# A change to a kernel

A Trainium2 kernel in raw Bass. Each change is traced through the code before it is run; then its result is given, and at the end why.

## The inputs

From the reference program:

~~~python
D_MODEL = 1024
BATCH = 1
SEQ = 256
DEPTH = 2
CHUNK = 64
N_A_LAYERS = DEPTH // 2
N_B_LAYERS = DEPTH - N_A_LAYERS
MIX_WIDTH = D_MODEL
MEM_TOKENS = 256
MEM_HEADS = 4
MEM_WIDTH = D_MODEL // 4
MEM_HEAD_DIM = MEM_WIDTH // MEM_HEADS
A_WIDTH = MIX_WIDTH - MEM_WIDTH
A_HEADS = 4
A_HEAD_DIM = A_WIDTH // A_HEADS
A_CONV = 4
B_HEAD_DIM = 64
B_HEADS = A_WIDTH // B_HEAD_DIM
B_WIDTH = B_HEADS * B_HEAD_DIM
BAND_CHUNKS = 9
BAND = BAND_CHUNKS * CHUNK
KV_PAD = BAND - CHUNK
MAX_REL = 128
REL_SIZE = MAX_REL + CHUNK
D_FF = ((8 * D_MODEL // 3 + 127) // 128) * 128
FFN_CONV = 3
A_IN = 4 * A_WIDTH + 2 * A_HEADS + MEM_WIDTH
B_IN = B_WIDTH + MEM_WIDTH
EPS = 1e-6
GRID_W = 64
CTX_LEN = 256
NA_HEADS = 8
NA_HEAD_DIM = 64
NA_WIDTH = NA_HEADS * NA_HEAD_DIM
NA_KH = 8
NA_KW = 16
HG_HEADS = 4
HG_KEY_DIM = 128
HG_VAL_DIM = 128
HG_KEY = HG_HEADS * HG_KEY_DIM
HG_VAL = HG_HEADS * HG_VAL_DIM
HG_CHUNK = 32
D_FF_2 = 2816
CONV_W = 3
N_EVEN = (DEPTH + 1) // 2
N_ODD = DEPTH // 2
def setup_inputs(seed=0):
    out = dict(first_inputs(seed))
    for name, value in second_inputs(seed + 1).items():
        if name != "x":
            out[name + "_2"] = value
    return out
def setup_inputs(seed=0):
    import zlib
    import numpy as np
    out = dict(_drawn_inputs(seed))
    spreads = {}
    factors = {'a_conv_b': 6.293,
     'ffn_conv_b': 3.687,
     'norm_mix_w_2': 4.556,
     'norm_ffn_w_2': 5.873,
     'na_rpb_2': 8.0,
     'hg_lb_logits_2': 8.0,
     'hg_norm_w_2': 8.0,
     'od_conv_b_2': 64.0,
     'ffn_conv_b_2': 8.0,
     'final_norm_w_2': 8.228}
    for name, (base, spread) in spreads.items():
        noise = np.random.default_rng([zlib.crc32(name.encode()), seed]).standard_normal(out[name].shape)
        drawn = base * np.exp(spread * noise) if base else spread * noise
        out[name] = __import__('jax').numpy.asarray(drawn.astype(out[name].dtype))
    for name, factor in factors.items():
        out[name] = (out[name] * factor).astype(out[name].dtype)
    return out
~~~

## The kernel

This version passes the check below. Parts that the changes do not touch are left out, as marked.

~~~python
import concourse.bass as bass
from concourse import mybir
from contextlib import ExitStack
FP = mybir.dt.float32
FR = mybir.dt.float32r
U32 = mybir.dt.uint32
ACT = mybir.ActivationFunctionType
ALU = mybir.AluOpType
AXX = mybir.AxisListType.X
P = 128
D = 1024
KB = D // P
T = 256
EPS = 1e-6
FF = 2816
NI = FF // 256
RING = 3
# ... lines 18 to 20 left out
HGH = 4
CH = 32
NCH = T // CH
STREAM = [
    ("mk0", 1, "fm", "ctx"), ("mv0", 1, "tm", "ctx"), ("mk1", 1, "fm", "ctx"), ("mv1", 1, "tm", "ctx"),
    ("a_qk", 6, "fm", "lat"), ("a_v", 3, "tm", "lat"), ("a_o", 3, "fm", "lat"), ("a_qm", 1, "fm", "lat"),
    ("ada_a", 8, "ada", None), ("a_out", 4, "fm", "mix"), ("ffn0", 3 * NI, "ffn", "lat"),
    ("kv_k", 3, "fm", "lat"), ("kv_v", 3, "tm", "lat"), ("b_q", 3, "fm", "lat"), ("b_qm", 1, "fm", "lat"),
    ("ada_b", 16, "ada", None), ("b_out", 4, "fm", "mix"), ("ffn1", 3 * NI, "ffn", "lat"),
    ("e_ff", 2, "fm2", "both"), ("e_fb", 2, "fm2", "both"), ("e_hi", 2, "tm2", "both"),
    ("e_hq", 2, "fm", "lat"), ("e_hg", 2, "fm", "lat"), ("ada_h", 24, "ada", None),
    ("e_nq", 2, "fm", "lat"), ("e_nk", 2, "fm2", "both"), ("e_nv", 2, "tm2", "both"),
# ... lines 33 to 35 left out
class Job:
    def __init__(self, unit, kind, half, src, number, banked):
        self.unit, self.kind, self.half, self.src = unit, kind, half, src
        self.number, self.banked = number, banked
def plan():
    jobs, unit, number, banked, last, ada, seen = {}, 0, 0, 0, [], {}, 0
    for name, units, kind, src in STREAM:
        out = []
        if kind == "ada":
            ada[name] = seen
            seen += units
        for u in range(units):
            for half in range(2 if kind.endswith("2") else 1):
                fills = kind != "ada" and not (kind == "ffn" and ffn_kind(u) == "down")
                out.append(Job(unit + u, kind, half, src, number, banked if fills else None))
                number += 1
                banked += fills
            last.append(number)
        jobs[name] = out
        unit += units
    return jobs, unit, last, ada
def ffn_kind(u):
    if u < 2:
# ... lines 59 to 65 stand in the diff
               ("fin_w2", 8), ("a_conv", 60), ("a_head", 6), ("ffn_conv", 4 * NI * 8), ("od_conv", 32),
               ("ada_b", 96), ("hg_lb", 16), ("hg_w", 4), ("cc", 16), ("gate_b", 8)]:
    VECS[_n] = (_at, _w)
    _at += _w
# ... lines 70 to 76 stand in the diff
HCONS = {"m_f": (0, T), "m_b": (T, T), "scan_f": (512, 512), "scan_b": (1024, 512)}
def build(nc, io, out):
    JN = JOBS
    with ExitStack() as ctx:
# ... lines 81 to 84 left out
        raw = [sb(f"raw{i}", [P, 2048]) for i in range(RING)]
        whi = [sb(f"whi{i}", [P, 2048], FR) for i in range(RING)]
        wlo = [sb(f"wlo{i}", [P, 2048], FR) for i in range(RING)]
# ... lines 88 to 99 left out
        lb = sb("lb", [P, 4, 2, HGH])
# ... lines 101 to 103 left out
        sc_hl = sb("sc_hl", [P, KB, 4], FR)
        mod = sb("mod", [P, 2, 48, 2])
# ... lines 106 to 108 left out
        def area(at, *shape):
            n = 1
            for s in shape:
                n *= s
            assert at + n <= arena_floats, (at, n)
            a = arena[:, at:at + n]
            if len(shape) == 1:
                return a
            if len(shape) == 2:
                return a.rearrange("p (a b) -> p a b", b=shape[1])
            return a.rearrange("p (a b c) -> p a b c", b=shape[1], c=shape[2])
# ... lines 120 to 157 left out
        hf = [area(0, HGH, 512), area(2048, HGH, 512)]
        hv = area(4096, 4, 512)
        hq = area(6144, HGH, T)
        hg = area(7168, HGH, T)
# ... lines 162 to 179 left out
        def vc(name, c=0, n=1):
            at = VECS[name][0] + c
            return vec[:, at:at + n]
        def cn(name):
            if name in HCONS:
                return idle(*HCONS[name])
            at, w = CONS[name]
            return con[:, at:at + w]
        def psum(name):
            return ctx.enter_context(nc.psum_tensor(name, [P, 512], FP))
        L = [psum("L0"), psum("L1")]
        Dn = [psum(f"D{i}") for i in range(4)]
# ... lines 192 to 197 stand in the diff
                        t=bufs[1], q=q[pr:pr + 64, h // 2, qb * P:qb * P + P], k=k(slice(pr, pr + 64), h // 2, w))
        def memory_tiles(layer, q):
            return [tile(h, qb, q, lambda p, c, w: mkv[p, layer, 0, c * T:c * T + w], T,
                         [mkv[:, layer, 1, kb * 256 + h * 64:kb * 256 + h * 64 + 64] for kb in range(2)],
# ... lines 202 to 213 left out
        raw_full = [sem(f"raw_full{i}") for i in range(RING)]
        unit_hi, unit_lo = sem("unit_hi"), sem("unit_lo")
        job_done, job_evac = sem("job_done"), sem("job_evac")
# ... lines 217 to 223 stand in the diff
            "ml_post", "ml_rv", "ml_rs", "ml_h", "mix_hi_done", "mix_lo_done", "ffn_act", "hdh_done", "hdl_done", "down_done",
            "at_sc", "at_max", "at_exp", "at_nrm", "at_tp", "at_pt", "at_o", "bias_ready", "hgf_sig", "hgq_silu",
            "lb_in", "lb_exp", "hg_fg", "hg_g", "hg_b", "hg_bd", "hg_e", "hg_kd", "hg_att", "hg_kdt",
            "hg_am", "hg_u", "hg_st", "hg_o", "hg_sq", "hg_ss", "hg_rv", "hg_rs", "hg_h", "od_h")}
        MIX = {"ml": 2, "memA": 4, "B": 12, "hg": 16, "na": 20, "od": 24}
# ... lines 229 to 232 left out
        def evacuated(name):
            j = JOBS[name][0]
            return j.banked
        def finished(name):
            return JOBS[name][-1].number + 1
        block = ctx.enter_context(nc.Block())
        @block.sync
        def _(sp):
            for v in range(RING):
                sp.dma_start(raw[v][:], io["units"][v]).then_inc(raw_full[v], 16)
            whole = NU // RING
            with sp.Fori(1, whole) as g:
                for r in range(RING):
                    sp.wait_ge(unit_lo, RING * g + (r + 1 - RING))
                    sp.dma_start(raw[r][:], io["units"][bass.ds(RING * g + r, 1)].rearrange("a p n -> (a p) n")) \
                        .then_inc(raw_full[r], 16)
            for v in range(whole * RING, NU):
                sp.wait_ge(unit_lo, v - RING + 1)
                sp.dma_start(raw[v % RING][:], io["units"][v]).then_inc(raw_full[v % RING], 16)
            for k in range(KB):
                sp.wait_ge(R["t_done"], KB * N_FINAL + k + 1)
# ... lines 254 to 256 left out
        def _(gp):
            def windows(ap, pattern):
                return bass.AP(tensor=ap.tensor, offset=ap.offset, ap=pattern)
            def lo(j):
# ... lines 261 to 263 left out
                nc.gpsimd.tensor_tensor(wlo[v % RING][:], raw[v % RING][:], whi[v % RING][:].bitcast(FP),
                                        ALU.subtract).then_inc(unit_lo, 1)
            nc.gpsimd.memset(ones[:], 1.0).then_inc(R["ones_set"], 1)
            gp.wait_ge(ld["con"], 16)
            for h in range(MH):
                gp.wait_ge(R["ml_e"], h + 1)
                for c in (0, T):
                    nc.gpsimd.tensor_tensor(m_e[:, c:c + P], m_e[:, c:c + P], cn("causal"), ALU.mult) \
                        .then_inc(R["ml_mask"], 1)
                for j in JOBS["ada_a"][2 * h:2 * h + 2]:
                    lo(j)
            gp.wait_ge(R["rs_done"], 3)
# ... lines 276 to 281 left out
            for j in JOBS["ada_b"]:
# ... lines 283 to 287 left out
            for j in JOBS["ada_h"]:
# ... lines 289 to 291 left out
                for h in range(8):
                    gp.dma_start(nbias[64 - 64 * half:128 - 64 * half, 6 * h:6 * h + 6, :],
                                 windows(io["nax"][h, 1 - half, 0:64], [[1, 64], [127, 6], [1, 64]])) \
                        .then_inc(ld["nbias"], 16)
# ... lines 296 to 309 stand in the diff
                for n, j in enumerate(JOBS[name]):
                    upto(j.unit + 2)
                    if after:
                        act.wait_ge(job_evac, j.banked + 1)
                        after(n, j)
            def square(src, i):
                A.activation(sq[:, 2 * i:2 * i + 2, :], src[:, 2 * i:2 * i + 2, :], ACT.Square) \
                    .then_inc(R["sq_done"], 1)
            def root():
                stats[0] += 1
                act.wait_ge(R["rv_done"], stats[0])
                A.activation(rs[:], var[:], ACT.Sqrt).then_inc(R["rs_done"], 1)
# ... lines 322 to 326 left out
            def apply(shift=None, col=0, before=None):
                base = KB * applied[0]
                applied[0] += 1
                if before:
                    act.wait_ge(job_done, before)
                for k in range(KB):
                    act.wait_ge(R["t_done"], base + k + 1)
                    dst = h_hi[:, k, col:col + T]
                    if shift is None:
                        A.activation(dst, t[:, k, :], ACT.Copy).then_inc(R["h_hi_done"], 1)
                    else:
                        A.activation(dst, t[:, k, :], ACT.Identity, bias=shift(k)).then_inc(R["h_hi_done"], 1)
            def ffn_parts(n):
                return lambda i: (R["x_ready"], 4 * n + i + 1)
            def attention(tl, t0, g0, ahead=False):
                n = len(tl)
                for i in range(n + 5):
                    if i < n:
# ... lines 345 to 348 left out
                        A.activation(a["p"][g % 3][:, 0:a["w"]], SB_[g % 3][:, 0:a["w"]], ACT.Exp,
                                     bias=small[g % 3][:, 0:1], accum_out=small[g % 3][:, 1:2]) \
                            .then_inc(R["at_exp"], 1)
                    if 0 <= i - 2 < n:
# ... lines 353 to 356 left out
                        A.activation(a["t"][g % 2][:, 0:a["w"]], PT_[g % 2][:, 0:a["w"]], ACT.Copy) \
                            .then_inc(R["at_pt"], 1)
                    if i >= 4 and (i - 4) % 4 == 3:
                        gg = (i - 4) // 4
                        act.wait_ge(R["at_o"], t0 + i - 3)
# ... lines 362 to 367 stand in the diff
                def wh(r, i):
                    s = (u0 + r) % RING
                    act.wait_ge(raw_full[s], i * 16 + 16 * ((u0 + r) // RING + 1))
                    act.wait_ge(job_done, i * 3 + (j0 + r - RING + 1))
                    A.activation(whi[s][:], raw[s][:], ACT.Copy).then_inc(unit_hi, 1)
                def gate(i):
                    act.wait_ge(job_evac, i * 2 + (b0 + 1))
                    A.activation(f_s, f_y, func).then_inc(R["ffn_act"], 1)
                def hidden(i, down):
                    act.wait_ge(job_evac, i * 2 + (b0 + 2))
                    if down is not None:
                        act.wait_ge(job_done, down)
                    A.activation(hd_hi[:], f_h, ACT.Copy).then_inc(R["hdh_done"], 1)
                upto(u0 + 2)
                gate(0)
                upto(u0 + 3)
                hidden(0, None)
                upto(u0 + 4)
                gate(1)
                upto(u0 + 5)
                upto(u0 + 6)
# ... lines 389 to 395 left out
                made[0] = u0 + 3 * (NI - 1) + 1
                i = NI - 1
                upto(u0 + 3 * i + 1)
                gate(i)
                upto(u0 + 3 * i + 2)
                upto(u0 + 3 * i + 3)
# ... lines 402 to 408 left out
            A.activation(h_hi[:, :, T:512], t[:], ACT.Copy).then_inc(R["ctx_hi"], 1)
# ... lines 410 to 414 left out
            A.activation(sc[:].rearrange("p k n -> p (k n)"), vc("cc", 0, 16), ACT.Silu).then_inc(R["cc_ready"], 1)
            act.wait_ge(R["cc_ready"], 1)
            A.activation(sc_hl[:, :, 0:2], sc[:], ACT.Copy).then_inc(R["sc_hi"], 1)
# ... lines 418 to 423 left out
            def q_silu(n, j):
                dst = (aq if n < 3 else ak)[:, 2 * (n % 3):2 * (n % 3) + 2, :]
                A.activation(dst, m_y[n % 2], ACT.Silu).then_inc(R["q_silu"], 1)
            def o_sig(n, j):
                dst = ao[:, 2 * n:2 * n + 2, :]
                A.activation(dst, dst, ACT.Sigmoid).then_inc(R["o_sig"], 1)
            jobs("a_qk", q_silu)
            act.wait_ge(R["gate_in"], 1)
            A.activation(g_row[0:4, 2, :], g_row[0:4, 2, :], ACT.Exp).then_inc(R["gate_e"], 1)
            act.wait_ge(R["gate_e"], 1)
            A.activation(g_row[0:4, 2, :], g_row[0:4, 2, :], ACT.Ln, bias=1.0).then_inc(R["gate_l"], 1)
            jobs("a_v")
            act.wait_ge(R["row_ready"], 1)
            A.activation(g_row[0:4, 5, :], g_row[0:4, 5, :], ACT.Exp, scale=-1.0).then_inc(R["em_exp"], 1)
            jobs("a_o", o_sig)
            jobs("a_qm")
            for h in range(MH + 1):
                if h < MH:
# ... lines 442 to 444 left out
                    A.activation(m_e, m_arg, ACT.Exp).then_inc(R["ml_e"], 1)
                if h:
                    _, _, pr = pieces(h - 1)
                    act.wait_ge(R["ml_num"], h)
                    if h > 1:
                        act.wait_ge(R["ml_ss"], h - 1)
                    A.activation(m_sq[:, 0, :], Dn[2][:, 0:T], ACT.Square).then_inc(R["ml_sq"], 1)
# ... lines 452 to 457 stand in the diff
                act.wait_ge(R["ml_h"], 4 * i + 4)
                A.activation(mix_hi[:, 3 * i:3 * i + 3, :], m_hm[:, 3 * i:3 * i + 3, :], ACT.Copy) \
                    .then_inc(R["mix_hi_done"], 1)
# ... lines 461 to 466 left out
            apply(before=finished("ffn0"))
            jobs("kv_k")
            jobs("kv_v")
            apply(before=finished("kv_v"))
# ... lines 471 to 478 left out
            applied[0] += 1
            stat(ctxx, lambda i: (ld["ctx"], 16))
            act.wait_ge(R["mod_ready"], 1)
            apply(lambda k: mod[:, 0, k, 1:2], T)
            stat(x, lambda i: (R["t_done"], KB * 5 + 2 * i + 2))
            apply(lambda k: mod[:, 0, k, 0:1])
            def f_sig(d):
                def run(n, j):
                    A.activation(hf[d][:, n, :], hf[d][:, n, :], ACT.Sigmoid).then_inc(R["hgf_sig"], 1)
                return run
            def hq_silu(dst):
                def run(n, j):
                    A.activation(dst[:, 2 * n:2 * n + 2, :], dst[:, 2 * n:2 * n + 2, :], ACT.Silu) \
# ... lines 492 to 499 left out
            A.activation(lb[:, 0:2], lb[:, 0:2], ACT.Exp).then_inc(R["lb_exp"], 1)
            ada0 = JOBS["ada_h"][0].unit
            for e in range(2 * HGH + 2):
                s = e % 2
                if e < 2 * HGH:
                    act.wait_ge(R["hg_fg"], e + 1)
                    A.activation(s_b[s], s_fg[s], ACT.Ln).then_inc(R["hg_g"], 1)
# ... lines 507 to 513 stand in the diff
                    if e > 1:
                        act.wait_ge(R["hg_o"], e - 1)
                    A.activation(s_q[s], s_b[s][:, 0:T], ACT.Exp).then_inc(R["hg_e"], 1)
                    A.activation(s_k[s], s_b[s][:, 0:T], ACT.Exp, scale=-1.0).then_inc(R["hg_e"], 1)
                    ends = s_b[s][:, CH - 1:T:CH] if s == 0 else s_b[s][:, 0:T:CH]
# ... lines 519 to 526 stand in the diff
                    A.activation(hf[0][:, h, 0:T], L[h % 2][:, 0:T], ACT.Square).then_inc(R["hg_sq"], 1)
                if e >= 3 and e % 2 == 1:
                    h = (e - 3) // 2
                    act.wait_ge(R["hg_rv"], h + 1)
                    A.activation(rs[:], var[:], ACT.Sqrt).then_inc(R["hg_rs"], 1)
                    act.wait_ge(R["hg_h"], h + 1)
# ... lines 533 to 539 stand in the diff
            attention(T_N, len(T_A) + len(T_B), 10)
            jobs("e_out", lambda n, j: square(x, n))
            root()
            apply(lambda k: mod[:, 0, 24 + k, 0:1])
# ... lines 544 to 546 left out
            apply(lambda k: mod[:, 1, k, 0:1])
            jobs("o_b")
            def o_round(n, j):
                if n % 2:
                    act.wait_ge(R["od_h"], n // 2 + 1)
                    A.activation(mix_hi[:, n - 1:n + 1, :], ocv, ACT.Copy).then_inc(R["mix_hi_done"], 1)
# ... lines 553 to 555 left out
            apply(lambda k: mod[:, 1, 24 + k, 0:1])
# ... lines 557 to 559 left out
        def _(dve):
            V = nc.vector
            steps, made, stats, applied, rounded = [0], [0], [0], [0], [0]
            def step(ins):
                ins.then_inc(dve_step, 1)
                steps[0] = steps[0] + 1
            def sync():
                dve.wait_ge(dve_step, steps[0])
            def lo(v):
                dve.wait_ge(unit_hi, v + 1)
                V.tensor_tensor(wlo[v % RING][:], raw[v % RING][:], whi[v % RING][:].bitcast(FP), ALU.subtract) \
                    .then_inc(unit_lo, 1)
            def upto(v):
                while made[0] <= min(v, NU - 1) and made[0] not in ADA_UNITS:
                    lo(made[0])
                    made[0] += 1
            def past_ada(name):
                assert made[0] == JOBS[name][0].unit
                made[0] = JOBS[name][-1].unit + 1
                dve.wait_ge(unit_lo, made[0])
# ... lines 580 to 582 left out
            def jobs(name, evac, after={}):
                for n, j in enumerate(JOBS[name]):
                    upto(j.unit + 2)
                    dve.wait_ge(job_done, j.number + 1)
# ... lines 587 to 591 left out
            def stat(dim=D):
                dve.wait_ge(R["ss_done"], stats[0] + 1)
# ... lines 594 to 596 left out
                V.reciprocal(var[:], var[:]).then_inc(R["rv_done"], 1)
            def apply(g, src=None, dst=None, shift=None, col=0, before=None, to_h=True):
                src = x if src is None else src
                dst = t if dst is None else dst
                dve.wait_ge(R["rs_done"], stats[0])
                if before:
                    dve.wait_ge(job_done, before)
                for k in range(KB + 1):
                    if k < KB:
                        V.scalar_tensor_tensor(dst[:, k, :], src[:, k, :], g(k), rs[:], ALU.mult, ALU.mult) \
                            .then_inc(R["t_done"], 1)
                    if to_h and k:
                        q = k - 1
                        dve.wait_ge(R["h_hi_done"], rounded[0] + q + 1)
# ... lines 611 to 664 left out
            def ffn(name, f, offsets, gate=None):
                j0, u0, b0 = JOBS[name][0].number, JOBS[name][0].unit, JOBS[name][0].banked
                at = VECS["ffn_conv"][0] + 8 * NI * f
                g_bank, u_bank = L[b0 % 2], L[(b0 + 1) % 2]
                def wl(r, i):
                    s = (u0 + r) % RING
                    dve.wait_ge(unit_hi, i * 3 + (u0 + r + 1))
                    V.tensor_tensor(wlo[s][:], raw[s][:], whi[s][:].bitcast(FP), ALU.subtract).then_inc(unit_lo, 1)
# ... lines 673 to 677 left out
                def convolve(i, g_job):
                    dve.wait_ge(job_done, g_job + 1)
                    conv(f_y, pair(g_bank[:]), [tap(i, n) for n in range(3)], tap(i, 3), offsets) \
                        .then_inc(job_evac, 1)
                def multiply(i, u_job):
                    dve.wait_ge(job_done, u_job + 1)
# ... lines 684 to 718 left out
                for n in range(4):
                    if n < 3:
                        dve.wait_ge(R["down_done"], 3 * f + n + 1)
                    else:
                        dve.wait_ge(job_done, finished(name))
                    if gate is None:
                        dst = x[:, 2 * n:2 * n + 2, :]
                        V.tensor_tensor(dst, dst, pair(Dn[n][:]), ALU.add).then_inc(R["x_ready"], 1)
# ... lines 727 to 736 left out
            dve.wait_ge(R["ctx_hi"], 1)
            V.tensor_tensor(h_lo[:, :, T:512], t[:], h_hi[:, :, T:512].bitcast(FP), ALU.subtract) \
                .then_inc(R["ctx_lo"], 1)
            upto(1)
            dve.wait_ge(R["sc_hi"], 1)
            V.tensor_tensor(sc_hl[:, :, 2:4], sc[:], sc_hl[:, :, 0:2].bitcast(FP), ALU.subtract) \
                .then_inc(R["sc_lo"], 1)
# ... lines 744 to 751 left out
            def qk_conv(n, j, b):
                if n >= 2:
                    dve.wait_ge(R["q_silu"], n - 1)
                at = VECS["a_conv"][0] + 10 * n
# ... lines 756 to 852 left out
            attention(T_A, 0, 0, MIX["ml"], "ada_a")
# ... lines 854 to 858 left out
            apply(lambda k: vc("kv_g", k), before=finished("ffn0"))
            jobs("kv_k", lambda n, j, b: V.tensor_copy(bk[:, 2 * n:2 * n + 2, :], pair(b[:])))
            jobs("kv_v", lambda n, j, b: V.tensor_copy(bv[:, :, 256 * n:256 * n + 256], pair(b[:])))
            apply(lambda k: vc("mix_g", KB + k), before=finished("kv_v"))
# ... lines 863 to 867 left out
            attention(T_B, len(T_A), 2, MIX["memA"], "ada_b")
            residual("b_out")
            stat()
# ... lines 871 to 882 stand in the diff
                                                 vc(name, at, KB), ALU.add, ALU.mult)
                    if n == len(gains) - 1:
                        ins.then_inc(R["mod_ready"], 1)
                    else:
                        step(ins)
                dve.wait_ge(R["mod_ready"], layer + 1)
# ... lines 889 to 892 left out
            apply(lambda k: gain[:, 0, k:k + 1], src=ctxx, shift=lambda k: mod[:, 0, k, 1:2], col=T)
            stat()
            dve.wait_ge(R["h_lo_done"], rounded[0])
            apply(lambda k: gain[:, 1, k:k + 1], shift=lambda k: mod[:, 0, k, 0:1])
# ... lines 897 to 908 left out
            step(V.tensor_tensor(lb[:, 3], lb[:, 0], lb[:, 1], ALU.add))
# ... lines 910 to 914 left out
            step(V.tensor_scalar(lb[:, 3], lb[:, 2], -1.0, 1.0, ALU.mult, ALU.add))
# ... lines 916 to 919 left out
            dve.wait_ge(R["hgf_sig"], 2 * HGH)
# ... lines 921 to 928 left out
            def forget(e):
                h, d = e // 2, e % 2
                V.tensor_scalar(s_fg[d], hf[d][:, h, :], lb[:, 3, d, h:h + 1], lb[:, 2, d, h:h + 1],
                                ALU.mult, ALU.add).then_inc(R["hg_fg"], 1)
# ... lines 933 to 1015 left out
            V.tensor_tensor(nbias, nbias, cn("na").unsqueeze(1).to_broadcast([P, 48, 64]), ALU.add) \
# ... lines 1017 to 1029 left out
            def short_conv(n):
                dve.wait_ge(job_evac, JOBS["o_cu"][2 * n + 1].banked + 1)
                at = VECS["od_conv"][0] + 8 * n
                if n:
                    dve.wait_ge(R["mix_lo_done"], MIX["na"] + n)
# ... lines 1035 to 1038 left out
                dve.wait_ge(R["mix_hi_done"], MIX["na"] + n + 1)
                V.tensor_tensor(mix_lo[:, 2 * n:2 * n + 2, :], ocv, mix_hi[:, 2 * n:2 * n + 2, :].bitcast(FP),
                                ALU.subtract).then_inc(R["mix_lo_done"], 1)
            for n, j in enumerate(JOBS["o_cu"]):
                upto(j.unit + 2)
                dve.wait_ge(job_done, j.number + 1)
# ... lines 1045 to 1055 left out
        def _(pe):
            mm = nc.tensor.matmul
            stats, h_in = [0], [0]
            def mm3(dst, w, h, start, stop):
                for n, (a, b) in enumerate(((0, 0), (0, 1), (1, 0))):
                    ins = mm(dst, w[a], h[b], start=start and n == 0, stop=stop and n == 2, skip_group_check=True)
                return ins
            def job(j, first=False, h_base=None):
                s = j.unit % RING
                w = [r[s][:].rearrange("p (k n) -> p k n", n=256) for r in (whi, wlo)]
                rows = (mix_hi, mix_lo) if j.src == "mix" else (h_hi, h_lo)
                c0, cw = {"lat": (0, T), "mix": (0, T), "ctx": (T, T), "both": (0, 512)}[j.src]
                pe.wait_ge(unit_lo, j.unit + 1)
# ... lines 1069 to 1071 left out
                for part in range(1 if j.kind == "fm2" else 2):
                    for k in range(KB):
                        if first and part == 0 and h_base is not None:
# ... lines 1075 to 1083 left out
                        else:
                            dst = b[:, part * 256:part * 256 + 256]
                            at = (c0 if j.kind == "tm" else j.half * T) + part * P
                            W = [q[:, k, at:at + P] for q in rows]
                            H = [q[:, k, :] for q in w]
                        ins = mm3(dst, W, H, k == 0, k == KB - 1)
                ins.then_inc(job_done, 1)
            def jobs(name, fresh=False, after={}):
                for n, j in enumerate(JOBS[name]):
                    job(j, n == 0, h_in[0] if fresh else None)
                    if n == 0 and fresh:
# ... lines 1095 to 1110 stand in the diff
                for k in (2 * i, 2 * i + 1):
                    ins = mm(N0[:, 0:T], ones[:, 0:P], sq[:, k, :], start=k == 0, stop=k == KB - 1)
                if i == 3:
                    ins.then_inc(R["ss_done"], 1)
                    stats[0] += 1
# ... lines 1116 to 1122 left out
            def attention(tl, t0, g0, mixbase, ada=None):
                n = len(tl)
                for i in range(n + 3):
                    if i < n:
# ... lines 1127 to 1130 left out
                        ins = mm(b[:, 0:a["w"]], a["q"], a["k"], start=True, stop=a["bias"] is None)
                        if a["bias"] is not None:
                            ins = mm(b[:, 0:a["nb"]], cn("flip"), a["bias"], start=False, stop=True)
                        ins.then_inc(R["at_sc"], 1)
                    if 0 <= i - 2 < n:
# ... lines 1136 to 1139 left out
                        for kb in range(a["w"] // P):
                            ins = nc.tensor.transpose(PT_[g % 2][:, kb * P:kb * P + P],
                                                      a["p"][g % 3][:, kb * P:kb * P + P], ident)
                        ins.then_inc(R["at_tp"], 1)
                    if i >= 3:
# ... lines 1145 to 1151 left out
                        for kb, v in enumerate(a["v"]):
                            ins = mm(dst, v, a["t"][g % 2][:, kb * P:kb * P + P], start=kb == 0,
                                     stop=kb == len(a["v"]) - 1)
# ... lines 1155 to 1160 stand in the diff
                def chunk(r, i, which):
                    s = (u0 + r) % RING
                    pe.wait_ge(unit_lo, i * 3 + (u0 + r + 1))
                    pe.wait_ge(job_evac, i * 2 + (b0 + which - 1))
                    b = L[(b0 + which) % 2]
                    w = [q[s][:].rearrange("p (k n) -> p k n", n=256) for q in (whi, wlo)]
# ... lines 1167 to 1170 left out
                    ins.then_inc(job_done, 1)
                def down(r, i, first=False):
                    s = (u0 + r) % RING
                    pe.wait_ge(unit_lo, i * 3 + (u0 + r + 1))
                    pe.wait_ge(R["hdl_done"], i + f * NI)
                    w = [q[s][:].rearrange("p (k n) -> p k n", n=D) for q in (whi, wlo)]
# ... lines 1177 to 1182 left out
                    ins.then_inc(job_done, 1)
                def last_down():
                    s = (u0 + 3 * NI - 1) % RING
                    pe.wait_ge(unit_lo, u0 + 3 * NI)
                    pe.wait_ge(R["hdl_done"], NI * (f + 1))
                    w = [q[s][:].rearrange("p (k n) -> p k n", n=D) for q in (whi, wlo)]
# ... lines 1189 to 1195 left out
                    ins.then_inc(job_done, 1)
# ... lines 1197 to 1211 left out
            pe.wait_ge(R["ctx_lo"], 1)
            jobs("mk0")
            pe.wait_ge(R["ones_set"], 1)
# ... lines 1215 to 1235 left out
            for tb in range(2):
                ins = nc.tensor.transpose(N0[:, 4 * tb:4 * tb + 4], g_row[0:4, 0, tb * P:tb * P + P],
                                          ident[0:4, 0:4])
# ... lines 1239 to 1241 left out
            def scores(h):
# ... lines 1243 to 1245 left out
                mm(Dn[1][:, 0:T], sel, g_row[0:4, 4, :], start=True, stop=True)
                mm(Dn[1][:, T:512], sel, g_row[0:4, 5, :], start=True, stop=True)
                for sb_, (c, w) in enumerate(((0, T), (T, P))):
                    q0 = T - w
                    mm(Dn[0][:, c:c + w], ak[:, full, sb_ * P:sb_ * P + P], aq[:, full, q0:T],
                       start=True, stop=False)
                    ins = mm(Dn[0][:, c:c + w], ak[hp, half, sb_ * P:sb_ * P + P], aq[hp, half, q0:T],
                             start=False, stop=True)
                ins.then_inc(R["ml_s"], 1)
            def weighted(dst, lhs):
                mm(dst, lhs(0), m_p[:, 0:T], start=True, stop=False)
                return mm(dst[:, P:T], lhs(1), m_p[:, T:T + P], start=False, stop=True)
            pe.wait_ge(R["em_ready"], 1)
            pe.wait_ge(R["q_silu"], 6)
            pe.wait_ge(R["sc_lo"], 1)
            scores(0)
            for h in range(MH):
# ... lines 1263 to 1266 left out
                    scores(h + 1)
                if h:
                    pe.wait_ge(R["ml_post"], h)
# ... lines 1270 to 1280 stand in the diff
            pe.wait_ge(R["mix_lo_done"], MIX["memA"])
            residual("a_out")
            ffn("ffn0", 0)
# ... lines 1284 to 1289 left out
            attention(T_B, len(T_A), 2, MIX["memA"], "ada_b")
# ... lines 1291 to 1303 left out
            def head_sums(h):
                pe.wait_ge(R["hg_sq"], h + 1)
                mm(N0[:, 0:T], ones[:, 0:P], hf[0][:, h, 0:T], start=True, stop=True).then_inc(R["hg_ss"], 1)
            for e in range(2 * HGH):
                h, d = e // 2, e % 2
                pe.wait_ge(R["hg_kd"], e + 1)
                for tb in range(2):
                    mm(Dn[0][:, tb * P:tb * P + P], s_k[d][:, tb * P:tb * P + P], s_q[d][:, tb * P:tb * P + P],
                       start=True, stop=True)
                for b in range(4):
                    ins = nc.tensor.transpose(Dn[1][:, b * P:b * P + P], s_bd[d][:, b * P:b * P + P], ident)
                ins.then_inc(R["hg_att"], 1)
                modulate("ada_h", 3 * e)
# ... lines 1317 to 1319 left out
                for tb in range(2):
                    mm(Dn[1][:, 0:P], s_kt[:, 2 + tb, :], hv[:, 2 + tb, h * P:h * P + P], start=tb == 0,
                       stop=tb == 1)
                for tb in range(2):
                    ins = mm(Dn[2 + tb][:], s_kt[:, tb, :], s_vb[:, tb, :], start=True, stop=True)
                ins.then_inc(R["hg_u"], 1)
                modulate("ada_h", 3 * e + 1)
# ... lines 1327 to 1330 left out
                for tb in range(2):
                    mm(L[h % 2][:, tb * P:tb * P + P], hv[:, tb, h * P:h * P + P], s_am[d][:, tb * P:tb * P + P],
                       start=d == 0 and tb == 0, stop=False, skip_group_check=True)
                for c in range(NCH):
                    ins = mm(L[h % 2][:, c * CH:c * CH + CH], s_st[:, c, :], s_q[d][:, c * CH:c * CH + CH],
                             start=False, stop=d == 1 and c == NCH - 1, skip_group_check=True)
# ... lines 1337 to 1342 stand in the diff
            jobs("e_nv")
            pe.wait_ge(job_evac, evacuated("e_out"))
            pe.wait_ge(R["bias_ready"], 3)
            attention(T_N, len(T_A) + len(T_B), 10, MIX["hg"])
            pe.wait_ge(R["mix_lo_done"], MIX["na"])
# ... lines 1348 to 1354 left out
def kernel(**inputs):
    import numpy as np
    import concourse.bacc as bacc
    from concourse.bass_utils import run_bass_kernel_spmd as run
    a = {k: np.asarray(v) for k, v in inputs.items()}
    def rows(m):
        return np.ascontiguousarray(m.T.reshape(KB, P, -1).transpose(1, 0, 2))
    def cols(v):
        v = v.reshape(v.shape[:-1] + (-1, P))
        return np.moveaxis(v, -1, 0)
# ... lines 1365 to 1367 left out
    def ffn_units(first, second, down):
# ... lines 1369 to 1373 left out
        return np.stack(out + [d[NI - 1]])
# ... lines 1375 to 1378 left out
    ada = [units(a["ada_w_2"][l]) for l in range(2)]
# ... lines 1380 to 1391 left out
    def taps(w, b, order):
        return np.concatenate([cols(w[list(order)]).transpose(0, 2, 1), cols(b)[:, :, None]], axis=2)
# ... lines 1394 to 1396 left out
    parts = {
# ... lines 1398 to 1402 left out
        "ffn_conv": np.stack(ffn_taps, 1),
        "od_conv": taps(a["od_conv_w_2"][0], a["od_conv_b_2"][0], CENTRED),
        "ada_b": cols(a["ada_b_2"]), "hg_lb": cols(a["hg_lb_logits_2"]), "hg_w": cols(a["hg_norm_w_2"][0]),
        "cc": cols(np.stack([a["c_2"][0], a["c_ctx_2"]])).transpose(0, 2, 1),
        "gate_b": np.broadcast_to(a["a_gate_b"][0], (P, 8)),
    }
    vecs = np.concatenate([parts[n].reshape(P, -1) for n in VECS], axis=1)
    i = np.arange(P)
    q, k = i[:, None], i[None, :]
    same = (q // CH) == (k // CH)
    f32 = np.float32
    scan_f, scan_b = np.ones((P, 512), f32), np.ones((P, 512), f32)
# ... lines 1415 to 1419 left out
    start = np.clip(c - 8, 0, 48)[:, None]
    cc = np.arange(64)[None, :]
    consts = {
# ... lines 1423 to 1428 stand in the diff
    hcons = np.concatenate([consts[n] for n in HCONS], axis=1)
    relx = np.pad(a["b_rel_bias"][0][:, ::-1], ((0, 0), (127, 193)), mode="edge")
    nax = np.pad(a["na_rpb_2"][0][:, 4:11, :], ((0, 0), (0, 0), (48, 48)))
    arrays = {
        "x": rows(a["x"][0]), "mem": rows(a["mem"][0]), "ctx": rows(a["ctx_2"][0]),
        "vecs": vecs, "cons": cons, "gate": wa[:, 3072:3080].reshape(KB, P, 8).transpose(1, 0, 2),
        "units": np.concatenate(stream), "hcons": hcons, "relx": relx, "nax": nax,
# ... lines 1436 to 1438 left out
    for n in arrays:
        arrays[n] = np.ascontiguousarray(arrays[n])
# ... lines 1441 to 1446 left out
~~~

## The check

Each version is built for the chip and then run in the instruction-level simulator with its race detector on. The run must end, and the outputs must be finite and agree with the reference within bounds. A version can fail by a data race, a semaphore race, a deadlock, NaN or inf, wrong values, a read of memory that it has not written, or a refusal by the build. The simulator fills memory that was never written with NaN and refuses most reads of bytes that still belong to an earlier tile.

## Change 1, to the kernel above

~~~diff
--- before.py
+++ after.py
@@ -59,7 +59,8 @@
         return ("g", "u")[u]
     return ("g", "u", "down")[(u - 2) % 3] if u < 3 * NI - 1 else "down"
 JOBS, NU, LAST, ADA = plan()
-ADA_UNITS = {j.unit for n in ADA for j in JOBS[n]}
+MODS = [(n, j) for n in ADA for j in JOBS[n]]
+ADA_UNITS = {j.unit for _, j in MODS}
 VECS = {}
 _at = 0
 for _n, _w in [("mix_g", 16), ("ffn_g", 16), ("kv_g", 8), ("fin_g", 8), ("mix_w2", 16), ("ffn_w2", 16),
@@ -70,7 +71,7 @@
 NVEC = _at
 CONS = {}
 _at = 0
-for _n, _w in [("ident", 128), ("flip", 128), ("causal", 128), ("row4", 4), ("na", 64)]:
+for _n, _w in [("ident", 128), ("flip", 128), ("causal", 128), ("row4", 4), ("fold", 2), ("na", 64)]:
     CONS[_n] = (_at, _w)
     _at += _w
 NCON = _at
@@ -192,6 +193,11 @@
         M0 = psum("M0")
         N0 = psum("N0")
         ident = cn("ident")
+        m_rows = M0[0:4, T:512]
+        spare = area(12960, 2 * P)
+        ada_row = {n: (spare[0:4, 0:P], spare[0:4, P:2 * P]) for n in ("ada_a", "ada_b")}
+        ada_row["ada_h"] = (area(14848, P)[0:4], cn("causal")[0:4])
+        m_cols = M0[:, 0:192].rearrange("p (a b) -> p a b", b=2)
         def tile(h, qb, q, k, w, v, mix, bufs, bias=None, nb=0):
             pr = (h % 2) * 64
             return dict(w=w, pr=pr, qb=qb, mix=mix + h // 2, bias=bias, nb=nb, v=v, p=bufs[0],
@@ -217,7 +223,7 @@
         out_done = sem("out_done")
         dve_step, act_step = sem("dve_step"), sem("act_step")
         R = {n: sem(n) for n in (
-            "ones_set", "cc_ready", "sc_hi", "sc_lo", "ctx_hi", "ctx_lo", "sq_done", "ss_done", "rv_done", "rs_done", "t_done",
+            "ones_set", "cc_ready", "sc_hi", "sc_lo", "ada_out", "ada_turned", "ctx_hi", "ctx_lo", "sq_done", "ss_done", "rv_done", "rs_done", "t_done",
             "h_hi_done", "h_lo_done", "x_ready", "mod_ready", "q_silu", "o_sig",
             "gate_tm", "gate_sum", "gate_T", "gate_in", "gate_e", "gate_l", "row_ready", "em_exp", "em_ready",
             "acol_T", "acol_ready", "ml_s", "ml_arg", "ml_e", "ml_mask", "ml_p", "ml_num", "ml_sq", "ml_ss",
@@ -296,14 +302,25 @@
         @block.scalar
         def _(act):
             A = nc.scalar
-            made, stats, applied, rounded = [0], [0], [0], [0]
+            made, stats, applied, copied = [0], [0], [0], [0]
             def hi(v):
                 act.wait_ge(raw_full[v % RING], 16 * (v // RING + 1))
                 if v >= RING:
                     act.wait_ge(job_done, LAST[v - RING])
                 A.activation(whi[v % RING][:], raw[v % RING][:], ACT.Copy).then_inc(unit_hi, 1)
+            def rows_out():
+                name, j = MODS[copied[0]]
+                act.wait_ge(job_done, j.number + 1)
+                if ADA[name] != copied[0]:
+                    act.wait_ge(R["ada_turned"], copied[0])
+                for c in range(2):
+                    A.activation(ada_row[name][c], m_rows[:, c * P:c * P + P], ACT.Copy) \
+                        .then_inc(R["ada_out"], 1)
+                copied[0] += 1
             def upto(v):
                 while made[0] <= min(v, NU - 1):
+                    if copied[0] < len(MODS) and made[0] - RING == MODS[copied[0]][1].unit:
+                        rows_out()
                     hi(made[0])
                     made[0] += 1
             def jobs(name, after=None):
@@ -362,6 +379,7 @@
                         A.activation(mix_hi[:, tl[i - 4]["mix"], :], OB[(g0 + gg) % 2][:, 0:T], ACT.Copy) \
                             .then_inc(R["mix_hi_done"], 1)
                     if ahead and i < n and i % 2:
+                        rows_out()
                         upto(made[0])
             def ffn(name, f, func):
                 j0, u0, b0 = JOBS[name][0].number, JOBS[name][0].unit, JOBS[name][0].banked
@@ -452,6 +470,7 @@
                     A.activation(m_sq[pr:pr + 64, 1, :], Dn[2][pr:pr + 64, T:512], ACT.Square) \
                         .then_inc(R["ml_sq"], 1)
                 upto(JOBS["ada_a"][0].unit + 2 * h + 1)
+            rows_out()
             act.wait_ge(R["ml_rv"], MH)
             A.activation(m_v, m_v, ACT.Sqrt).then_inc(R["ml_rs"], 1)
             for i in range(2):
@@ -507,7 +526,7 @@
                 if 0 < e <= 2 * HGH:
                     act.wait_ge(R["hg_att"], e)
                     A.activation(s_kt.rearrange("p a b -> p (a b)"), Dn[1][:], ACT.Copy).then_inc(R["hg_kdt"], 1)
-                if 0 < e < 2 * HGH:
+                if 0 < e <= 2 * HGH:
                     upto(ada0 + 3 * e)
                 if e < 2 * HGH:
                     act.wait_ge(R["hg_b"], e + 1)
@@ -519,8 +538,8 @@
                     A.activation(s_dec[s][:], ends, ACT.Exp).then_inc(R["hg_e"], 1)
                     act.wait_ge(R["hg_bd"], e + 1)
                     A.activation(s_bd[s], s_bd[s], ACT.Exp).then_inc(R["hg_e"], 1)
-                    if e:
-                        upto(ada0 + 3 * e + 1)
+                if 0 < e <= 2 * HGH:
+                    upto(ada0 + 3 * e + 1)
                 if e >= 2 and e % 2 == 0:
                     h = e // 2 - 1
                     act.wait_ge(R["hg_o"], e)
@@ -533,7 +552,7 @@
                     A.activation(mix_hi[:, 4 + h, :], hf[0][:, h, T:512], ACT.Copy).then_inc(R["mix_hi_done"], 1)
                 if e < 2 * HGH:
                     upto(ada0 + 3 * e + 2)
-            upto(made[0] + 1)
+            rows_out()
             jobs("e_nq")
             jobs("e_nk")
             jobs("e_nv")
@@ -871,12 +890,9 @@
             apply(lambda k: vc("ffn_g", KB + k))
             ffn("ffn1", 1, CAUSAL3)
             def modulation(layer, gains):
-                dve.wait_ge(job_done, finished(("ada_b", "ada_h")[layer]))
+                dve.wait_ge(R["ada_turned"], 24 * (layer + 1))
                 bias = vc("ada_b", 48 * layer, 48).unsqueeze(2).to_broadcast([P, 48, 2])
-                both = M0[:, 192 * layer:192 * layer + 192].rearrange("p (a b) -> p a b", b=4)
-                step(V.tensor_tensor(mod[:, layer, :, :], both[:, :, 0:2], bias, ALU.add))
-                sync()
-                step(V.tensor_tensor(mod[:, layer, :, :], both[:, :, 2:4], mod[:, layer, :, :], ALU.add))
+                step(V.tensor_tensor(mod[:, layer, :, :], m_cols[:, 48 * layer:48 * layer + 48, :], bias, ALU.add))
                 sync()
                 for n, (slot, blk, c, name, at) in enumerate(gains):
                     ins = V.scalar_tensor_tensor(gain[:, slot, :], mod[:, layer, blk:blk + KB, c], 1.0,
@@ -1095,16 +1111,22 @@
                         h_in[0] += KB
                     if n in after:
                         after[n]()
+            def turn(n):
+                pe.wait_ge(R["ada_out"], 2 * n + 2)
+                name = MODS[n][0]
+                for c in range(2):
+                    ins = mm(m_cols[:, 2 * n + c, :], ada_row[name][c], cn("fold")[0:4], start=True,
+                             stop=True)
+                ins.then_inc(R["ada_turned"], 1)
             def modulate(name, u):
                 v, n = JOBS[name][u].unit, ADA[name] + u
+                if u:
+                    turn(n - 1)
                 pe.wait_ge(unit_lo, v + 1)
-                for c in range(2):
-                    at = 4 * (2 * n + c)
-                    for k in range(KB):
-                        for q in (whi, wlo):
-                            w = q[v % RING][:, k * 256 + c * P:k * 256 + c * P + P]
-                            ins = mm(M0[:, at:at + 4], w, sc_hl[:, k, :], start=k == 0 and q is whi,
-                                     stop=k == KB - 1 and q is wlo, skip_group_check=True)
+                for k in range(KB):
+                    for q in (whi, wlo):
+                        ins = mm(m_rows, sc_hl[:, k, :], q[v % RING][:, k * 256:k * 256 + 256],
+                                 start=k == 0 and q is whi, stop=k == KB - 1 and q is wlo)
                 ins.then_inc(job_done, 1)
             def sums(i):
                 pe.wait_ge(R["sq_done"], 4 * stats[0] + i + 1)
@@ -1155,6 +1177,8 @@
                         ins.then_inc(R["at_o"], 1)
                     if ada and i < n and i % 2 == 0:
                         modulate(ada, i // 2)
+                if ada:
+                    turn(23)
             def ffn(name, f):
                 jl = JOBS[name]
                 j0, u0, b0 = jl[0].number, jl[0].unit, jl[0].banked
@@ -1270,11 +1294,12 @@
                 weighted(Dn[2][:, 0:T], lambda s: av[:, s, full * P:full * P + P])
                 weighted(Dn[2][hp, T:512], lambda s: av[:, s, half * P + pr:half * P + pr + 64])
                 weighted(Dn[3][:, 0:T], lambda s: ones[:, 0:P]).then_inc(R["ml_num"], 1)
-                modulate("ada_a", 2 * h)
                 pe.wait_ge(R["ml_sq"], 2 * h + 2)
                 mm(N0[:, 0:T], ones[:, 0:P], m_sq[:, 0, :], start=True, stop=False)
                 mm(N0[:, 0:T], ones[hp, 0:P], m_sq[hp, 1, :], start=False, stop=True).then_inc(R["ml_ss"], 1)
+                modulate("ada_a", 2 * h)
                 modulate("ada_a", 2 * h + 1)
+            turn(7)
             pe.wait_ge(R["mix_lo_done"], MIX["ml"])
             pe.wait_ge(job_evac, evacuated("a_out"))
             attention(T_A, 0, 0, MIX["ml"])
@@ -1337,6 +1362,7 @@
                 ins.then_inc(R["hg_o"], 1)
                 modulate("ada_h", 3 * e + 2)
             head_sums(HGH - 1)
+            turn(47)
             pe.wait_ge(R["mix_lo_done"], MIX["hg"])
             jobs("e_nq")
             jobs("e_nk")
@@ -1423,6 +1449,7 @@
         "ident": np.eye(P, dtype=f32), "flip": np.eye(P, dtype=f32)[::-1], "causal": (q <= k).astype(f32),
         "m_f": np.tile((same & (q <= k)).astype(f32), (1, 2)), "m_b": np.tile((same & (q >= k)).astype(f32), (1, 2)),
         "scan_f": scan_f, "scan_b": scan_b, "row4": (i[:, None] // CH == np.arange(4)[None]).astype(f32),
+        "fold": (np.minimum(i, 4)[:, None] % 2 == np.arange(2)[None]).astype(f32) * (i[:, None] < 4),
         "na": np.where((cc >= start) & (cc < start + 16), 0, NEG).astype(f32)[::-1],
     }
     cons = np.concatenate([consts[n] for n in CONS], axis=1)
~~~

### Trace

1. The hunks in order.
 - `MODS` lists 48 (name, job) pairs; `ADA_UNITS` is the same set of units as before.
 - `CONS` gains "fold", 2 columns; `NCON` grows by 8 bytes a partition.
 - New views: `m_rows` (M0 partitions 0-3, columns 256-511), `m_cols` (M0 columns 0-191), and `ada_row` buffers in arena 12960-13215, arena 14848-14975 and "causal".
 - Semaphores `ada_out` and `ada_turned` are added.
 - ScalarE gains `rows_out`, called in `upto`, in attention with `ahead`, after the ml loop and after the hg loop; two of the `upto` calls of hg are widened to e=8.
 - VectorE `modulation` waits `ada_turned` and does one add.
 - TensorE gains `turn`; `modulate` now writes 4x256 rows; its ml call moves after `ml_ss`; final turns 7, 23 and 47 are added.
 - The host builds "fold".

2. Arithmetic. `sc_hl[:, k, :]` is [128,4], columns 0:2 high and 2:4 low. As stationary operand it gives 4 rows, and `whi`/`wlo` slices [128,256] stream. Both are float32r; the output is 4x256 fp32, 1 KiB in one bank. The four high/low products are those of the old code. "fold" row i gives min(i,4)%2 for i<4, so rows 0,2 go to column 0 and rows 1,3 to column 1: high plus low per conditioning vector. The turn's lhsT is [4,128] and rhs [4,2], both fp32 starting at partition 0, output [128,2]. Index 2n+c reaches 95, inside `m_cols`. Layer 1 starts at 48, which is unit 24 times 2, and `ADA["ada_h"]` is 24. VectorE reads [P,48,2] plus a bias of the same shape. This closes.

3. Accumulation bits. Does a turn's `start=True` in M0 cut an open `m_rows` group? The Trainium skill's PSUM page says that `first_mm` clears bits, not data, over the bank in the written quadrants. In `modulate`, `turn(n - 1)` stands before the first row matmul, and the row group runs 16 matmuls with no other M0 write. Each turn is one matmul with start and stop. Finished columns keep their data. Closed.

4. Bank collision and overwriting. ScalarE reads `m_rows` after `act.wait_ge(job_done, j.number + 1)`. The next TensorE write in M0 is `turn(n)`, behind `ada_out >= 2n+2`, which needs both copies. The u=0 calls have no turn, but turns 7 and 23 have already waited for those copies. VectorE reads layer 0 after `ada_turned` 24; `ada_h` starts in the hg loop behind `hg_kd`, whose data descends from that modulation. Layer 1 waits for 48, the last turn. No pair is left unordered here.

5. Row buffers. `rows_out` for n waits `ada_turned >= n` unless it is the first of a stream. For n=8 the buffer is the one turn(7) read. Job 8's `job_done` comes from a later matmul, and matmuls complete in program order by the TensorE page, so turn(7) has read it. For n=24 the buffers differ. Both increments of `ada_out` come from ScalarE, and all of `ada_turned` from TensorE.

6. Units: ada_a 17-24, ada_b 72-87, ada_h 135-158. The ml loop: `jobs("a_qm")` leaves made=19.
 - ScalarE h=0: `upto(18)` does nothing.
 - h=1: after `ml_num` 1 and the squares, hi(19), rows_out(0), hi(20). TensorE h=0 did `ml_ss`, then modulate 0 (lo 17 by GpSimd after `ml_e` 1), then waits in turn(0) for `ada_out` 2. It arrives.
 - h=2: rows_out(1) for unit 18, hi(21), rows_out(2) for unit 19. The latter needs modulate 2 in TensorE h=1, whose turn(1) wants 4: just supplied.
 - h=3: rows 3 and 4.
 - h=4: rows 5 and 6 with hi(25) and hi(26); then the explicit `rows_out()` gives row 7, and turn(7) wants 16.
 ScalarE's `ml_ss` h-1 is issued before the modulates that depend on its later copies. No cycle.

7. Attention over T_B. 16 modulates at even i fit 32 tiles. The `jobs("b_qm")` call leaves made=74. Row 8 is copied at i=1, then hi(74); the automatic test compares 71 with `MODS[9]` at 73, so it makes no second copy. Middle, i=15: row 15 (unit 79), hi(81). Last, i=31: row 23 (unit 87), hi(89). TensorE at i=2k wants row 8+k-1, copied by ScalarE at i=2k-1, where it needs only TensorE work up to iteration 2k-1. turn(23) wants 48 and gets it. The call with `ahead` is left out, so its presence is assumed from the old `upto` schedule.

8. The hg loop. `jobs("e_hg")` leaves made=137.
 - e=0: hi(137).
 - e=1: after `hg_att` 1, row 24 and hi(138); after the exps, row 25 and hi(139); at the end row 26 and hi(140). TensorE e=0 raises `hg_att`, then modulate 0; `hg_u`, then modulate 1 wanting row 24; `hg_o`, then modulate 2 wanting row 25.
 In general ScalarE e copies the three rows of TensorE e-1. At e=7 it ends with made=159. At e=8, which the widened conditions admit, rows 45 and 46 are copied with hi(159) and hi(160). The final `rows_out()` is row 47. made is 161, the value that the old `upto(made[0] + 1)` left. The e=8 `upto` waits for modulates 21 and 22, both before head_sums(3).

9. Can `hg_rv` at odd e close a cycle? At e=3 ScalarE waits `hg_rv` 1 before copying the row of u=8, and TensorE modulate 9 (its e=3) waits for that row. `head_sums(0)` must therefore be issued before modulate 9. It needs `hg_sq` 1 from ScalarE e=2, after only rows up to u=4, so the row copies alone rule out no place in TensorE e=2: modulate 7 wants the row of u=6 and modulate 8 that of u=7, both copied before the `hg_rv` wait. Its call inside the loop is left out, so the exact place cannot be read. The last one, `head_sums(HGH - 1)`, is printed before turn(47), and ScalarE needs it before its last `rows_out()`. That order is right.

10. Storage. "causal" is read by GpSimd in the ml loop only, among printed lines; its rows 0-3 are overwritten from ada_h on, long after `ml_mask`. "fold" is in `con`; TensorE's first read is turn(0), after transposes with `ident` from the same load. The arena ranges 12960-13215 and 14848-14975 have neighbours in left-out lines (120-157, the `s_` tiles, `nbias`), so overlap cannot be decided. `area` asserts only the end of the arena.

11. ScalarE reads of PSUM and [4,128] writes to SBUF are legal; so are the TensorE operands at partition 0. The removed `job_done` wait in `modulation` is covered, since turn n follows job n. The removed `sync` goes with the removed second add.

12. Weighing. No printed line yields a fault. The riskiest new access is ScalarE's read of `m_rows` in the bank where TensorE also writes the columns; it is closed by `pe.wait_ge(R["ada_out"], 2 * n + 2)` ahead of every such write. The remaining risks are an arena overlap, which would be a race or wrong values, and the place of `head_sums`, which could make a deadlock. The forecast is a pass.

Verdict before the run: it passes the check (chance of passing: 77 in 100).

### Result

The version passed the check.

## Why change 1 passed

A near version deadlocked:

~~~text
DeadlockException: Deadlock detected!
simulate(): machine quiescent with 48 timeline(s) still parked — deadlock:
  core 0 I-12675: parked on SemWait { wait: SyncWait { sync_type: semaphore, id: 113, ant_name: Some("unit_lo"), wait_mode: sem_ge_reg, wait_value: None, wait_reg: Some("SP_tmp_62") }, receive_overhead_ns: 0 }
  core 0 I-1571: parked on SemWait { wait: SyncWait { sync_type: semaphore, id: 190, ant_name: Some("hg_o"), wait_mode: sem_ge_imm, wait_value: Some(8), wait_reg: None }, receive_overhead_ns: 8 }
[cut]
~~~

From that version to this one:

~~~diff
--- before.py
+++ after.py
@@ -527,5 +527,5 @@
                     act.wait_ge(R["hg_att"], e)
                     A.activation(s_kt.rearrange("p a b -> p (a b)"), Dn[1][:], ACT.Copy).then_inc(R["hg_kdt"], 1)
-                if 0 < e < 2 * HGH:
+                if 0 < e <= 2 * HGH:
                     upto(ada0 + 3 * e)
                 if e < 2 * HGH:
@@ -539,6 +539,6 @@
                     act.wait_ge(R["hg_bd"], e + 1)
                     A.activation(s_bd[s], s_bd[s], ACT.Exp).then_inc(R["hg_e"], 1)
-                    if e:
-                        upto(ada0 + 3 * e + 1)
+                if 0 < e <= 2 * HGH:
+                    upto(ada0 + 3 * e + 1)
                 if e >= 2 and e % 2 == 0:
                     h = e // 2 - 1
@@ -553,5 +553,4 @@
                 if e < 2 * HGH:
                     upto(ada0 + 3 * e + 2)
-            upto(made[0] + 1)
             rows_out()
             jobs("e_nq")
~~~

The easiest place to break was the end of the hg loop. TensorE at e=7 issues modulate 21, raises `hg_u`, issues modulate 22, then raises `hg_o` 8. Modulate 22 starts with the turn of the job at u=21 (`if u: turn(n - 1)`), which waits for that job's two `ada_out` increments. `upto` copies the rows when `made[0] - RING` equals the job's unit, so u=21 (unit 156) is copied before `hi(159)`, that is, in `upto(ada0 + 24)`.

In the near version ScalarE leaves e=7 with made 159 and rows copied up to u=20. Its conditions skip both calls at e=8, so it goes on to `act.wait_ge(R["hg_o"], e)` with 8, while `upto(made[0] + 1)` stands after the loop. TensorE waits for the copy and ScalarE for `hg_o` 8: a cycle. The message shows a wait on `hg_o` at 8, likely ScalarE's. The `unit_lo` wait, likely SP's from its register name, is a consequence.

With `0 < e <= 2 * HGH` both calls run at e=8 before that wait, copying u=21 and u=22. Modulate 22 and the `hg_o` 8 matmuls proceed, and modulate 23 has its row for `head_sums(HGH - 1)` to follow. The final `rows_out()` copies u=23. The rule, that a copy must precede any wait whose increment lies behind its turn, comes from the code.

On a chip. No chip run of this version is shown, and a pass in the simulator leaves that open.

The trace in hindsight. Step 8 decided it: rows 45 and 46 are copied at e=8, and made ends at 161. It tested this order against `head_sums(3)` but did not name the tighter wait, `hg_o` at 8, which stands right after those calls and on which the near version stopped.

Step 3 is false in "Each turn is one matmul with start and stop": `for c in range(2)` issues two, each with start and stop. Its conclusion holds, since neither accumulates onto the other.

Steps 7, 9 and 10 rested partly on left-out lines: the `ahead` call, the place of the inner `head_sums`, and the arena neighbours. The pass settles for the simulator that none of them produced a deadlock, a reported race or values out of bounds.

To carry over. When a change makes TensorE wait for a ScalarE copy between steps of a software-pipelined loop, recount the last trips: each copy must be issued before any ScalarE wait whose increment TensorE reaches only after using that copy.
